# A change to a kernel

A Trainium2 kernel in Tile. Each change is traced through the code before it is run; then its result is given, and at the end why.

## The inputs

From the reference program:

~~~python
D_MODEL = 2048
BATCH = 1
SEQ = 256
DEPTH = 1
RET_HEADS = 4
RET_DV = D_MODEL // RET_HEADS
RET_DK = RET_DV // 2
RET_CHUNK = 256
RET_THETA = 10000.0
ATT_HEAD_DIM = 64
ATT_HEADS = D_MODEL // ATT_HEAD_DIM
ATT_KV_HEADS = ATT_HEADS // 8
WINDOW = 128
ATT_BLOCK = WINDOW
ROPE_THETA = 500000.0
ROPE_DIM = ATT_HEAD_DIM // 4
D_FF = ((-(-8 * D_MODEL // 3) + 255) // 256) * 256
DEEPNORM_ALPHA = (2.0 * DEPTH) ** 0.25
DEEPNORM_BETA = (8.0 * DEPTH) ** -0.25
LN_EPS = 1e-5
GN_EPS = 1e-5
kernel_name = 'hybrid_retention_swa_sink_deepnorm'
_drawn_inputs = setup_inputs
def setup_inputs(seed: int = 0) -> dict:
    key = jax.random.key(seed)
    ks = jax.random.split(key, 16)
    f32 = jnp.float32
    x = jax.random.normal(ks[0], (BATCH, SEQ, D_MODEL), f32)
    start = jax.random.randint(ks[1], (BATCH, 1), 0, 1024, dtype=jnp.int32)
    positions = start + jnp.arange(SEQ, dtype=jnp.int32)[None, :]
    sizes = _in_proj_sizes()
    scales = _in_proj_scales()
    seg_keys = jax.random.split(ks[2], len(sizes))
    w_in = jnp.concatenate(
        [jax.random.normal(sk, (DEPTH, D_MODEL, sz), f32) * (D_MODEL ** -0.5 * sc)
         for sk, sz, sc in zip(seg_keys, sizes, scales)], axis=-1)
    ret_gn_g = 1.0 + 0.02 * jax.random.normal(ks[3], (DEPTH, RET_HEADS * RET_DV), f32)
    ret_gn_b = 0.02 * jax.random.normal(ks[4], (DEPTH, RET_HEADS * RET_DV), f32)
    att_sinks = 0.5 * jax.random.normal(ks[5], (DEPTH, ATT_HEADS), f32)
    w_out = jax.random.normal(ks[6], (DEPTH, D_MODEL, D_MODEL), f32) * (D_MODEL ** -0.5 * DEEPNORM_BETA)
    ln1_g = 1.0 + 0.02 * jax.random.normal(ks[7], (DEPTH, D_MODEL), f32)
    ln1_b = 0.02 * jax.random.normal(ks[8], (DEPTH, D_MODEL), f32)
    w_gate = jax.random.normal(ks[9], (DEPTH, D_MODEL, D_FF), f32) * (D_MODEL ** -0.5 * DEEPNORM_BETA)
    w_up = jax.random.normal(ks[10], (DEPTH, D_MODEL, D_FF), f32) * (D_MODEL ** -0.5 * DEEPNORM_BETA)
    w_down = jax.random.normal(ks[11], (DEPTH, D_FF, D_MODEL), f32) * (D_FF ** -0.5 * DEEPNORM_BETA)
    ln2_g = 1.0 + 0.02 * jax.random.normal(ks[12], (DEPTH, D_MODEL), f32)
    ln2_b = 0.02 * jax.random.normal(ks[13], (DEPTH, D_MODEL), f32)
    return {'x': x, 'positions': positions, 'w_in': w_in, 'ret_gn_g': ret_gn_g,
            'ret_gn_b': ret_gn_b, 'att_sinks': att_sinks, 'w_out': w_out,
            'ln1_g': ln1_g, 'ln1_b': ln1_b, 'w_gate': w_gate, 'w_up': w_up,
            'w_down': w_down, 'ln2_g': ln2_g, 'ln2_b': ln2_b}
def setup_inputs(seed=0):
    import zlib
    import numpy as np
    out = dict(_drawn_inputs(seed))
    spreads = {}
    factors = {'ret_gn_g': 28.672,
     'ret_gn_b': 27.774,
     'att_sinks': 60.668,
     'ln1_g': 7.593,
     'ln1_b': 7.7,
     'ln2_g': 8.407,
     'ln2_b': 8.045}
    for name, (base, spread) in spreads.items():
        noise = np.random.default_rng([zlib.crc32(name.encode()), seed]).standard_normal(out[name].shape)
        drawn = base * np.exp(spread * noise) if base else spread * noise
        out[name] = jnp.asarray(drawn.astype(out[name].dtype))
    for name, factor in factors.items():
        out[name] = (out[name] * factor).astype(out[name].dtype)
    return out
~~~

## The kernel

This version passes the check below.

~~~python
import math
from contextlib import ExitStack
import numpy as np
import concourse.bass as bass
import concourse.tile as tile
from concourse import mybir
F32 = mybir.dt.float32
F32R = mybir.dt.float32r
I32 = mybir.dt.int32
AF = mybir.ActivationFunctionType
ALU = mybir.AluOpType
RIGHT = "right"
P = 128
SEQ = 256
DM = 2048
DFF = 5632
C = 512
KT = DM // P
KB = 4
KS = 4
HD = 64
NSPL = 3
NSPL0 = 3
NWARM = 2
AKD = 7
NQ = 3
NGEN = 3
PC = 2
NH = 32
NKV = 4
RH = 4
ALPHA = 2.0 ** 0.25
EPS = 1e-5
NEG = -3.0e38
TWO_PI = 2.0 * math.pi
PI_LO = 3.1415925
FREQ_HEX = (
    "0000803f6c176e3f906f5d3ffcf14d3fd1893f3fa723323f72ad253f69161a3fef4e0f3f8048053f32ebf73e5893e63e"
    "1572d63eaf71c73ef17db93e0f84ac3e9072a03e3039953ed3c88a3e6613813eb217703e014c5f3e16ad4f3eec25413e"
    "eea2333eea11273ef1611b3e4583103e4467063e9c00fa3d7183e83d793fd83dcd1ec93d0b0dbb3d3ef7ad3dc7cba13d"
    "427a963d6bf38b3d1d29823d451c723d702c613deb6b513d7fc5423d6f25353d5e79283d40b01c3d33ba113d7188073d"
    "811afc3cb777ea3cc010da3c88cfca3c7f9fbc3c886daf3ce327a33c03be973c8a208d3c2a41833c3025743ceb10633c"
    "7e2e533c8d68443c2cab363cdae3293c61011e3cbef3123c0eac083ced38fe3b3070ec3bf1e5db3be683cc3b5635be3b"
    "ffe6b03beb86a43b7d04993b2d508e3b905b843b7a32763b74f9643bdff4543b240f463b3434383b63512b3b58551f3b"
    "ed2f143b1ed2093bf42d003be86cee3a0bbfdd3ae63bce3a90cebf3a9763b23aeae8a53ab84d9a3a60828f3a5878853a"
    "3044783a1ee6663a11bf563a49b9473a88c0393afec12c3a2aac203ac36e153aa6fa0a3aba41013adf6df039259cdf39"
    "a1f7cf39416bc13969e3b339e24da739b8999b3926b79039849786395c5a7a39ead668391d8d58390267493932503b39"
    "ad352e39d805223943b01639a8250c39d55702392c73f238437de13817b7d1380000803fb093463ec8081a3d4ff7ee3b"
    "215db93af8c88f39c4105f38a7072d37"
)
NFR = 136
LINE = 32
NFL = 144
def _split_const(v, grid, parts):
    out = []
    for i in range(parts - 1):
        g = 2.0 ** grid[i]
        q = round(v / g) * g
        out.append(q)
        v -= q
    out.append(v)
    return out
INV2PI = 1.0 / TWO_PI
def _frac_scaled(e):
    from fractions import Fraction
    pi = Fraction(31415926535897932384626433832795028841971693993751, 10 ** 49)
    v = Fraction(2) ** e / (2 * pi)
    return v - round(v)
def _digits(e, g1, g2):
    v = _frac_scaled(e)
    s = 2.0 ** e
    out = []
    for g in (g1, g2):
        from fractions import Fraction
        q = Fraction(2) ** g
        d = round(v / q) * q
        out.append(float(d) / s)
        v -= d
    out.append(float(v) / s)
    return out
def layer_kernel(ctx, tc, a, out):
    nc = tc.nc
    PS = bass.MemoryType.PSUM
    const = ctx.enter_context(tc.tile_pool(name="const", bufs=1))
    edge = ctx.enter_context(tc.tile_pool(name="edge", bufs=1, side=RIGHT))
    edge.tile([P, LINE - 8], F32, name="edge")
    rawp = ctx.enter_context(tc.tile_pool(name="raw", bufs=3))
    spl = ctx.enter_context(tc.tile_pool(name="spl", bufs=NSPL))
    psc = ExitStack()
    psp = {}
    for nm, nb in (("acc", 4), ("tr", 2), ("mx", 2)):
        psp[nm] = psc.enter_context(tc.tile_pool(name=nm, bufs=nb, space=PS))
    def bank(kind, shape):
        if "all" in psp:
            return psp["all"].tile(shape, F32, name="bank")
        return psp[kind].tile(shape, F32, name=kind)
    small = ctx.enter_context(tc.tile_pool(name="small", bufs=4))
    bg = []
    class Job:
        def __init__(self, gen, deps=()):
            self.gen, self.deps, self.over = gen, list(deps), False
            bg.append(self)
        def ready(self):
            return all(d.over for d in self.deps)
        def step(self):
            try:
                next(self.gen)
            except StopIteration:
                self.over = True
                bg.remove(self)
    def pump(n):
        for _ in range(n):
            for j in [j for j in bg if j.ready()][:NGEN]:
                j.step()
    def drain():
        while bg:
            pump(1)
    class Chunk:
        def __init__(self, src, nk, lhs, done, sizes=None, order=None):
            self.src, self.nk, self.lhs, self.done = src, nk, lhs, done
            sizes = sizes or [KB] * (nk // KB)
            self.blocks = []
            self.steps = []
            k = 0
            for n in sizes:
                self.blocks.append((k, n))
                for i in range(0, n, KS):
                    m = min(KS, n - i)
                    self.steps.append((k + i, m, len(self.blocks) - 1, i))
                k += n
            ns = len(self.steps)
            self.order = order(ns) if order else [(i, (0, 1)) for i in range(ns)]
            self.raw = {}
            self.hl = {}
            self.uses = {}
            self.left = [nk, nk]
            for i, ts in self.order:
                self.uses[i] = self.uses.get(i, 0) + 1
            self.acc = [None, None]
        def slot(self, i):
            return ("spl", NSPL) if self.src is not None else ("spl0", NSPL0)
        def dma(self, b):
            k, n = self.blocks[b]
            if self.src is None:
                x_dma(b)
                self.raw[b] = xraw[b][:, :, SEQ:]
                return
            r = rawp.tile([P, KB, C], F32, name="raw")
            if n == KB:
                nc.sync.dma_start(out=r, in_=self.src[k // KB])
            else:
                o = k % KB
                nc.sync.dma_start(out=r[:, 0:n], in_=self.src[k // KB][:, o:o + n])
            self.raw[b] = r
        def cast(self, i):
            k, m, b, o = self.steps[i]
            r = self.raw[b][:, o:o + m]
            if self.src is None:
                h = ini.tile([P, max(XS), C], F32R, name="wh1", bufs=NSPL0)
                l = ini.tile([P, max(XS), C], F32R, name="wl1", bufs=NSPL0)
            else:
                h = spl.tile([P, KS, C], F32R, name="wh")
                l = spl.tile([P, KS, C], F32R, name="wl")
            nc.scalar.copy(out=h[:, 0:m], in_=r)
            nc.vector.tensor_sub(out=l[:, 0:m], in0=r, in1=h[:, 0:m].bitcast(F32))
            self.hl[i] = (h, l)
        def mm(self, i, ts):
            k0, m, _, _ = self.steps[i]
            wh, wl = self.hl[i]
            for j in range(m):
                k = k0 + j
                for t in ts:
                    if self.acc[t] is None:
                        self.acc[t] = bank("acc", [P, C])
                    st = self.left[t] == self.nk
                    self.left[t] -= 1
                    sp = self.left[t] == 0
                    xh, xl = self.lhs(k, t)
                    nc.tensor.matmul(self.acc[t], lhsT=xh, rhs=wh[:, j], start=st, stop=False)
                    nc.tensor.matmul(self.acc[t], lhsT=xh, rhs=wl[:, j], start=False, stop=False)
                    nc.tensor.matmul(self.acc[t], lhsT=xl, rhs=wh[:, j], start=False, stop=sp)
            self.uses[i] -= 1
            if not self.uses[i]:
                del self.hl[i]
                return 1
            return 0
        def finish(self, ts):
            for t in ts:
                if self.left[t] == 0:
                    self.done(self, t)
    class PairChunk:
        FORM = {"R": (("P1", "A11", 0), ("C11", "A12", 1), ("C12", "S4", 2)),
                "T": (("P5", "S1", 0), ("P7", "S3", 1), ("P6", "S2", 2), ("C21", "A22", 3))}
        def __init__(self, src, seq, lhs, lhs_s, mid, done):
            self.src, self.blocks, self.lhs, self.lhs_s, self.mid, self.done = src, seq, lhs, lhs_s, mid, done
            self.steps = []
            self.need = {}
            for b, (kind, kp) in enumerate(seq):
                for u in ("RT" if kind == "S" else "s"):
                    self.steps.append((u, kp, b))
                    for p, _ in self.parts(u, kp):
                        self.need[p] = self.need.get(p, 0) + 1
            self.order = [(i, (0, 1)) for i in range(len(self.steps))]
            self.left = dict(self.need)
            self.raw = {}
            self.hl = {}
            self.acc = {}
            self.at = 0
            self.last_s = max([i for i, st in enumerate(self.steps) if st[0] == "T"], default=-1)
        def parts(self, u, kp):
            if u == "s":
                out_ = []
                for j, (kk, c) in enumerate(((0, 1), (0, 0), (1, 0), (1, 1))):
                    for t in range(2):
                        out_.append((f"C{t + 1}{c + 1}", (j, 2 * kp + kk, t)))
                return out_
            return [(p, (j, x)) for p, x, j in self.FORM[u]]
        def slot(self, i):
            return ("sp2", 1) if self.steps[i][0] == "T" else ("spl", NSPL)
        def dma(self, b):
            r = rawp.tile([P, KB, C], F32, name="raw")
            nc.sync.dma_start(out=r, in_=self.src[self.blocks[b][1]])
            self.raw[b] = r
        def cast(self, i):
            u, kp, b = self.steps[i]
            r = self.raw[b]
            if u == "R":
                x = sc["tp"].tile([P, 4, C], F32, name="tsum")
                nc.vector.tensor_sub(out=x[:, 0:2], in0=r[:, 0:1].broadcast_to([P, 2, C]), in1=r[:, 1:4:2])
                nc.vector.tensor_sub(out=x[:, 2], in0=r[:, 1], in1=x[:, 1])
                nc.vector.tensor_sub(out=x[:, 3], in0=r[:, 2], in1=x[:, 2])
                self.tsum = x
            if u == "T":
                h = sc["sp2"].tile([P, KS, C], F32R, name="th")
                l = sc["sp2"].tile([P, KS, C], F32R, name="tl")
                r, h_, l_ = self.tsum, h, l
            else:
                h = spl.tile([P, KS, C], F32R, name="wh")
                l = spl.tile([P, KS, C], F32R, name="wl")
                h_, l_ = h, l
                if u == "R":
                    r, h_, l_ = r[:, 1:4], h[:, 0:3], l[:, 0:3]
            nc.scalar.copy(out=h_, in_=r)
            nc.vector.tensor_sub(out=l_, in0=r, in1=h_.bitcast(F32))
            self.hl[i] = (h, l)
        def mm(self, i, ts):
            u, kp, b = self.steps[i]
            wh, wl = self.hl.pop(i)
            for p, arg in self.parts(u, kp):
                j = arg[0]
                if u == "s":
                    xh, xl = self.lhs(arg[1], arg[2])
                elif arg[1][0] == "A":
                    xh, xl = self.lhs(2 * kp + int(arg[1][2]) - 1, int(arg[1][1]) - 1)
                else:
                    xh, xl = self.lhs_s(kp, int(arg[1][1]) - 1)
                if p not in self.acc:
                    self.acc[p] = bank("acc", [P, C])
                st = self.left[p] == self.need[p]
                self.left[p] -= 1
                sp = self.left[p] == 0
                nc.tensor.matmul(self.acc[p], lhsT=xh, rhs=wh[:, j], start=st, stop=False)
                nc.tensor.matmul(self.acc[p], lhsT=xh, rhs=wl[:, j], start=False, stop=False)
                nc.tensor.matmul(self.acc[p], lhsT=xl, rhs=wh[:, j], start=False, stop=sp)
            self.at = i
            return 1
        def finish(self, ts):
            if self.at == self.last_s:
                self.mid(self)
            if self.at == len(self.steps) - 1:
                self.done(self)
    LOOK_B = 3
    XB = 4
    class Stream:
        def __init__(self):
            self.steps = []
            self.casts = []
            self.blocks = []
            self.si = self.ci = self.bi = 0
            self.live = {}
            self.precast = {}
        def add(self, ch):
            nb = len(self.blocks)
            self.blocks += [(ch, b) for b in range(len(ch.blocks))]
            self.casts += [(ch, i, nb + st[2]) for i, st in enumerate(ch.steps)]
            self.steps += [(ch, i, ts) for i, ts in ch.order]
        def ahead(self):
            while True:
                cb = self.casts[min(self.ci, len(self.casts) - 1)][2]
                while self.bi < min(len(self.blocks), cb + LOOK_B):
                    ch, b = self.blocks[self.bi]
                    ch.dma(b)
                    self.bi += 1
                if self.ci >= len(self.casts):
                    return
                ch, i, _ = self.casts[self.ci]
                nm, cap = ch.slot(i)
                if self.live.get(nm, 0) >= cap:
                    return
                if self.ci in self.precast:
                    self.precast.pop(self.ci)()
                ch.cast(i)
                self.ci += 1
                self.live[nm] = self.live.get(nm, 0) + 1
        def run(self, upto, pieces):
            while self.si < upto:
                self.ahead()
                ch, i, ts = self.steps[self.si]
                self.live[ch.slot(i)[0]] -= ch.mm(i, ts)
                self.si += 1
                ch.finish(ts)
                pump(pieces)
    stream = Stream()
    jobs = {}
    NC0 = P + NFR
    cst = const.tile([P, LINE * -(-NC0 // LINE)], F32, name="cst")
    ident = cst[:, 0:P]
    freq = cst[:, P:NC0]
    halfpi = const.tile([P, LINE], F32, name="halfpi")[:, 0:1]
    nc.gpsimd.memset(halfpi, math.pi / 2)
    def bcast_cols(dram, c0, n):
        return dram[0:1, c0:c0 + n].broadcast_to([P, n])
    def split_evict(dst_h, dst_l, src):
        nc.scalar.copy(out=dst_h, in_=src)
        nc.vector.tensor_sub(out=dst_l, in0=src, in1=dst_h.bitcast(F32))
    def rsqrt(dst, var):
        t = small.tile([P, 1], F32, name="rs")
        nc.vector.tensor_scalar(out=t, in0=var, scalar1=EPS, scalar2=None, op0=ALU.add)
        nc.vector.reciprocal(out=t, in_=t)
        nc.scalar.activation(out=dst, in_=t, func=AF.Sqrt)
    inp = ExitStack()
    xp = inp.enter_context(tc.tile_pool(name="xp", bufs=1))
    msk = xp.tile([P, RH * 384 + 256], F32, name="msk")
    dmask = msk[:, 0:RH * 384].rearrange("p (h c) -> p h c", h=RH)
    bmask = msk[:, RH * 384:]
    sinks = xp.tile([P, NH], F32, name="sinks")
    cosr = xp.tile([P, 2, NFL], F32, name="cosr")[:, :, 0:NFR]
    sinr = xp.tile([P, 2, NFL], F32, name="sinr")[:, :, 0:NFR]
    sinn = xp.tile([P, 2, NFL], F32, name="sinn")[:, :, 0:NFR]
    xh = xp.tile([P, KT, SEQ], F32R, name="xh")
    xl = xp.tile([P, KT, SEQ], F32R, name="xl")
    att = xp.tile([P, 2, DM], F32, name="att")
    st_all = xp.tile([P, RH, 384], F32, name="st_all")
    kT = xp.tile([P, NKV, SEQ], F32, name="kT")
    kvt = xp.tile([P, 2, C], F32, name="kvt")
    isc = ExitStack()
    ini = isc.enter_context(tc.tile_pool(name="ini", bufs=1))
    warm = ini.tile([P, P + C], F32, name="warm")
    nc.gpsimd.memset(warm, 0.0)
    nc.scalar.copy(out=halfpi, in_=halfpi)
    for i in range(NWARM):
        wp = bank("tr", [P, C])
        nc.tensor.matmul(wp, lhsT=warm[:, 0:P], rhs=warm[:, P:P + C], start=True, stop=True)
    XS = [1, 1, 2, 2, 2, 2, 2, 2, 2]
    xraw = {}
    def x_dma(b):
        k = sum(XS[:b])
        r = ini.tile([P, max(XS), SEQ + C], F32, name="xraw", bufs=XB)
        nc.sync.dma_start(out=r[:, 0:XS[b]], in_=a["xw"][:, k:k + XS[b]])
        xraw[b] = r
        if b == 2:
            nc.scalar.dma_start(out=cst[:, 0:NC0], in_=a["consts"][:, 0:NC0])
            xraw["pos"] = ini.tile([P, LINE], I32, name="posi")[:, 0:2]
            nc.scalar.dma_start(out=xraw["pos"], in_=a["pos"])
    def x_cast(b):
        k = sum(XS[:b])
        ks = slice(k, k + XS[b])
        r = xraw[b][:, 0:XS[b], 0:SEQ]
        nc.scalar.copy(out=xh[:, ks], in_=r)
        nc.vector.tensor_sub(out=xl[:, ks], in0=r, in1=xh[:, ks].bitcast(F32))
    def lhs_x(k, t):
        return xh[:, k, t * P:(t + 1) * P], xl[:, k, t * P:(t + 1) * P]
    def tables():
        posi = xraw["pos"]
        posf = ini.tile([P, 2], F32, name="posf")
        nc.vector.tensor_copy(out=posf, in_=posi)
        ang = ini.tile([P, 2, NFR], F32, name="ang")
        for t in range(2):
            nc.vector.tensor_scalar(out=ang[:, t], in0=freq, scalar1=posf[:, t:t + 1], scalar2=None, op0=ALU.mult)
        yield
        SH = [P, 2, NFR]
        cur = ang
        digs = []
        for i, e in enumerate((20, 8, -4)):
            m = 1.5 * 2.0 ** (23 + e)
            d = ini.tile(SH, F32, name=f"dig{i}")
            nc.vector.tensor_scalar(out=d, in0=cur, scalar1=m, scalar2=m, op0=ALU.add, op1=ALU.subtract)
            nc.vector.tensor_sub(out=cur, in0=cur, in1=d)
            digs.append(d)
            yield
        c20 = _digits(20, -12, -24)
        c8 = _digits(8, -12, -24)
        c4 = _digits(-4, -18, -30)
        M0 = 1.5 * 2.0 ** 23
        hi = None
        tmp = ini.tile(SH, F32, name="ttmp")
        for i, cc in enumerate((c20, c8, c4)):
            t = ini.tile(SH, F32, name=f"th{i}")
            nc.vector.tensor_scalar(out=t, in0=digs[i], scalar1=cc[0], scalar2=None, op0=ALU.mult)
            nc.vector.tensor_scalar(out=tmp, in0=t, scalar1=M0, scalar2=M0, op0=ALU.add, op1=ALU.subtract)
            nc.vector.tensor_sub(out=t, in0=t, in1=tmp)
            if hi is None:
                hi = t
            else:
                nc.vector.tensor_add(out=hi, in0=hi, in1=t)
            yield
        nc.vector.tensor_scalar(out=tmp, in0=hi, scalar1=M0, scalar2=M0, op0=ALU.add, op1=ALU.subtract)
        nc.vector.tensor_sub(out=hi, in0=hi, in1=tmp)
        nc.vector.tensor_scalar(out=cur, in0=cur, scalar1=INV2PI, scalar2=None, op0=ALU.mult)
        for d, k in ((digs[1], c8[2]), (digs[0], c20[2]), (digs[2], c4[2]), (digs[2], c4[1]), (digs[1], c8[1]), (digs[0], c20[1])):
            nc.vector.scalar_tensor_tensor(out=cur, in0=d, scalar=k, in1=cur, op0=ALU.mult, op1=ALU.add)
            yield
        nc.vector.tensor_add(out=hi, in0=hi, in1=cur)
        yield
        nc.vector.tensor_scalar(out=tmp, in0=hi, scalar1=M0, scalar2=M0, op0=ALU.add, op1=ALU.subtract)
        nc.vector.tensor_sub(out=hi, in0=hi, in1=tmp)
        nc.vector.tensor_scalar(out=hi, in0=hi, scalar1=TWO_PI, scalar2=PI_LO, op0=ALU.mult, op1=ALU.min)
        nc.vector.tensor_scalar(out=hi, in0=hi, scalar1=-PI_LO, scalar2=None, op0=ALU.max)
        nc.vector.scalar_tensor_tensor(out=tmp, in0=hi, scalar=-1.0, in1=hi, op0=ALU.mult, op1=ALU.max)
        nc.scalar.activation(out=sinr, in_=hi, func=AF.Sin)
        nc.scalar.activation(out=sinn, in_=hi, func=AF.Sin, scale=-1.0)
        nc.scalar.activation(out=cosr, in_=tmp, func=AF.Sin, scale=-1.0, bias=halfpi)
        yield
    def rot_small(x16, t, n):
        sh = [P, n, 2, 8]
        t1 = ap_.tile([P, n, 2, 8], F32, name="ra")
        t2 = ap_.tile([P, n, 2, 8], F32, name="rb")
        cs = cosr[:, t, 128:136].unsqueeze(1).unsqueeze(1).broadcast_to(sh)
        sp = sinr[:, t, 128:136].unsqueeze(1).broadcast_to([P, n, 8])
        sn = sinn[:, t, 128:136].unsqueeze(1).broadcast_to([P, n, 8])
        nc.vector.tensor_mul(out=t1, in0=x16, in1=cs)
        nc.vector.tensor_mul(out=t2[:, :, 0], in0=x16[:, :, 1], in1=sn)
        nc.vector.tensor_mul(out=t2[:, :, 1], in0=x16[:, :, 0], in1=sp)
        nc.vector.tensor_add(out=x16, in0=t1, in1=t2)
    def transpose4(srcs):
        ps = bank("tr", [P, 4, P])
        for i, s in enumerate(srcs):
            nc.tensor.transpose(ps[:, i], s, ident)
        return ps
    def done_akv(ch, t):
        nc.scalar.copy(out=kvt[:, t], in_=ch.acc[t])
        if t:
            jobs["akv"] = Job(akv_bg())
    def akv_bg():
        for _ in range(AKD):
            yield
        for t in range(2):
            rot_small(kvt[:, t, 0:256].rearrange("p (h d) -> p h d", d=HD)[:, :, 0:16].rearrange("p h (a b) -> p h a b", a=2), t, NKV)
            kd = ap_.tile([P, NKV, 2, HD], F32, name="kd")
            kv_ = kvt[:, t, 0:256].rearrange("p (h d) -> p h d", d=HD)
            for u in range(2):
                nc.vector.tensor_copy(out=kd[:, :, u], in_=kv_)
            yield
            ps = transpose4([kd[:, g].rearrange("p a d -> p (a d)") for g in range(NKV)])
            yield
            nc.scalar.copy(out=kT[:, :, t * P:(t + 1) * P], in_=ps)
            yield
    def done_aq(ch, t, g):
        q = ap_.tile([P, C], F32, name="q", bufs=4)
        nc.scalar.copy(out=q, in_=ch.acc[t])
        Job(attention(g, t, q), [jobs["akv"]])
    def attention(g, t, q):
        rot_small(q.rearrange("p (h d) -> p h d", d=HD)[:, :, 0:16].rearrange("p h (a b) -> p h a b", a=2), t, 8)
        yield
        ps = transpose4([q[:, i * P:(i + 1) * P] for i in range(4)])
        yield
        qT = ap_.tile([P, 4, P], F32, name="qT")
        nc.scalar.copy(out=qT, in_=ps)
        yield
        nk = t + 1
        W = nk * P
        per = C // W
        sm = ap_.tile([P, 8, W], F32, name="sm")
        mx = small.tile([P, 8], F32, name="mx8")
        sums = small.tile([P, 8], F32, name="sums")
        mk = bmask[:, P:2 * P] if t == 0 else bmask
        for j in range(4 // per):
            sps = [bank("mx", [P, per, W]) for _ in range(2)]
            hs = [(j * 2 * per + 2 * i + u, u, i) for i in range(per) for u in range(2)]
            for h, u, i in hs:
                nc.tensor.matmul(sps[u][:, i], lhsT=qT[u * HD:(u + 1) * HD, h // 2], rhs=kT[u * HD:(u + 1) * HD, g, 0:W], start=True, stop=True)
            yield
            for h, u, i in hs:
                nc.vector.tensor_tensor_reduce(out=sm[:, h], in0=sps[u][:, i], in1=mk, scale=HD ** -0.5,
                                               scalar=sinks[:, g * 8 + h:g * 8 + h + 1],
                                               op0=ALU.add, op1=ALU.max, accum_out=mx[:, h:h + 1])
        es = small.tile([P, 8], F32, name="es")
        nc.vector.tensor_sub(out=es, in0=sinks[:, g * 8:g * 8 + 8], in1=mx)
        nm = small.tile([P, 8], F32, name="nm")
        nc.vector.tensor_scalar(out=nm, in0=mx, scalar1=-1.0, scalar2=None, op0=ALU.mult)
        nc.scalar.activation(out=es, in_=es, func=AF.Exp)
        for h in range(8):
            nc.scalar.activation(out=sm[:, h], in_=sm[:, h], func=AF.Exp, bias=nm[:, h:h + 1], accum_out=sums[:, h:h + 1])
            if h == 3:
                yield
        nc.vector.tensor_add(out=sums, in0=sums, in1=es)
        nc.vector.reciprocal(out=sums, in_=sums)
        yield
        po = bank("mx", [P, 8, HD])
        per = 4 // nk
        for j in range(8 // per):
            ps = transpose4([sm[:, j * per + i, b * P:(b + 1) * P] for i in range(per) for b in range(nk)])
            yield
            pT = ap_.tile([P, 4, P], F32, name="pT")
            nc.scalar.copy(out=pT, in_=ps)
            yield
            for i in range(per):
                h = j * per + i
                for b in range(nk):
                    nc.tensor.matmul(po[:, h], lhsT=pT[:, i * nk + b], rhs=kvt[:, b, 256 + g * HD:256 + (g + 1) * HD],
                                     start=b == 0, stop=b == nk - 1)
        yield
        nc.vector.tensor_mul(out=att[:, t, g * C:(g + 1) * C].rearrange("p (h d) -> p h d", d=HD), in0=po,
                             in1=sums.unsqueeze(2).broadcast_to([P, 8, HD]))
    rT = {}
    def done_rqk(ch, t, which, pair):
        if t == 0:
            rT[which] = ap_.tile([P, 4, SEQ], F32, name=f"r{which}T", bufs=1)
        dst = rT[which]
        r = ap_.tile([P, 2, 2, P], F32, name="rt", bufs=4)
        t2 = ap_.tile([P, 2, 2, P], F32, name="rt2", bufs=2)
        x = ch.acc[t].rearrange("p (h a d) -> p h a d", h=2, a=2)
        cs = cosr[:, t, 0:P].unsqueeze(1).unsqueeze(1).broadcast_to([P, 2, 2, P])
        sp = sinr[:, t, 0:P].unsqueeze(1).broadcast_to([P, 2, P])
        sn = sinn[:, t, 0:P].unsqueeze(1).broadcast_to([P, 2, P])
        nc.vector.tensor_mul(out=r, in0=x, in1=cs)
        nc.vector.tensor_mul(out=t2[:, :, 0], in0=x[:, :, 1], in1=sn)
        nc.vector.tensor_mul(out=t2[:, :, 1], in0=x[:, :, 0], in1=sp)
        nc.vector.tensor_add(out=r, in0=r, in1=t2)
        jobs[which, t] = Job(rqk_bg(dst, t, r))
        if which == "k" and t:
            jobs["sc", pair] = Job(scores(rT["q"], rT["k"], pair), [jobs[w, u] for w in "qk" for u in range(2)])
    def rqk_bg(dst, t, r):
        rf = r.rearrange("p h a d -> p (h a) d")
        ps = transpose4([rf[:, i] for i in range(4)])
        yield
        nc.scalar.copy(out=dst[:, :, t * P:(t + 1) * P], in_=ps)
        yield
    def scores(qT, kTt, pair):
        for i in range(2):
            h = pair * 2 + i
            ps = bank("mx", [P, 384])
            for d in range(2):
                nc.tensor.matmul(ps[:, 0:256], lhsT=kTt[:, i * 2 + d, 0:P], rhs=qT[:, i * 2 + d, :], start=d == 0, stop=d == 1)
            for d in range(2):
                nc.tensor.matmul(ps[:, 256:384], lhsT=kTt[:, i * 2 + d, P:SEQ], rhs=qT[:, i * 2 + d, P:SEQ], start=d == 0, stop=d == 1)
            yield
            nc.vector.tensor_mul(out=st_all[:, h], in0=ps, in1=dmask[:, h])
            yield
    sl = {}
    def done_rv(ch, t, j):
        if t == 0:
            v = gp.tile([P, 2, C], F32, name="v", bufs=1)
            gg = gp.tile([P, C], F32, name="gg")
            gb = gp.tile([P, C], F32, name="gb")
            nc.sync.dma_start(out=gg, in_=bcast_cols(a["gn_g"], j * C, C))
            nc.sync.dma_start(out=gb, in_=bcast_cols(a["gn_b"], j * C, C))
            y = gp.tile([P, 2, C], F32, name="y")
            sl[j] = (y, v, gg, gb)
        y, v, gg, gb = sl[j]
        nc.scalar.copy(out=v[:, t], in_=ch.acc[t])
        if t:
            jobs["y", j] = Job(inner(j, v, y, gg, gb), [jobs["sc", j // 2]])
    def inner(j, v, y, gg, gb):
        for t in range(2):
            ps = bank("mx", [P, C])
            nc.tensor.matmul(ps, lhsT=st_all[:, j, t * P:(t + 1) * P], rhs=v[:, 0], start=True, stop=t == 0)
            if t:
                nc.tensor.matmul(ps, lhsT=st_all[:, j, 256:384], rhs=v[:, 1], start=False, stop=True)
            yield
            bs = small.tile([P, 6], F32, name="bs")
            mv = small.tile([P, 2], F32, name="mv")
            rs = small.tile([P, 1], F32, name="rsd")
            nc.vector.bn_stats(out=bs, in_=ps)
            nc.vector.bn_aggr(out=mv, in_=bs)
            rsqrt(rs, mv[:, 1:2])
            yield
            nc.vector.tensor_scalar(out=y[:, t], in0=ps, scalar1=mv[:, 0:1], scalar2=rs, op0=ALU.subtract, op1=ALU.mult)
            nc.vector.tensor_mul(out=y[:, t], in0=y[:, t], in1=gg)
            yield
            nc.vector.tensor_add(out=y[:, t], in0=y[:, t], in1=gb)
            yield
    def gate(ch, t, j, kind):
        sg = gp.tile([P, C], F32, name="sg", bufs=4)
        nc.scalar.activation(out=sg, in_=ch.acc[t], func=AF.Sigmoid)
        if kind == "r":
            nc.vector.tensor_mul(out=sg, in0=sg, in1=ch.acc[t])
        sgs[t] = sg
        if t:
            jobs["y", j] = Job(gate_bg(j, kind, sl[j][0], list(sgs)), [jobs["y", j]])
    sgs = [None, None]
    def gate_bg(j, kind, y, sgs):
        cols = slice(j * C, (j + 1) * C)
        for t in range(2):
            if kind == "b":
                nc.vector.tensor_mul(out=sgs[t], in0=sgs[t], in1=att[:, t, cols])
                nc.vector.tensor_add(out=y[:, t], in0=y[:, t], in1=sgs[t])
                yield
                ps = transpose4([y[:, t, i * P:(i + 1) * P] for i in range(4)])
                yield
                tk = slice(t * P, (t + 1) * P)
                split_evict(mh[:, j * 4:j * 4 + 4, tk], ml[:, j * 4:j * 4 + 4, tk], ps)
                yield
            else:
                nc.vector.tensor_mul(out=y[:, t], in0=y[:, t], in1=sgs[t])
                yield
    win = a["w_in"]
    def inchunk(i, done):
        stream.add(Chunk([win[i - 1, b] for b in range(KT // KB)] if i else None, KT, lhs_x, done, sizes=None if i else XS))
    n = 0
    inchunk(n, done_akv); n += 1
    mark_0 = len(stream.steps) - 1
    for g in range(NKV):
        inchunk(n, lambda ch, t, g=g: done_aq(ch, t, g)); n += 1
    for pr in range(2):
        inchunk(n, lambda ch, t, pr=pr: done_rqk(ch, t, "q", pr)); n += 1
        inchunk(n, lambda ch, t, pr=pr: done_rqk(ch, t, "k", pr)); n += 1
    mark_a = len(stream.steps) + 3
    for j in range(4):
        inchunk(n, lambda ch, t, j=j: done_rv(ch, t, j)); n += 1
        inchunk(n, lambda ch, t, j=j: gate(ch, t, j, "a")); n += 1
        inchunk(n, lambda ch, t, j=j: gate(ch, t, j, "r")); n += 1
        inchunk(n, lambda ch, t, j=j: gate(ch, t, j, "b")); n += 1
    mark_b = len(stream.steps)
    sc = {}
    def lhs_m(k, t):
        return mh[:, k, t * P:(t + 1) * P], ml[:, k, t * P:(t + 1) * P]
    def stagger(keep):
        def f(ns):
            lo = range(ns - keep, ns)
            return [(i, (0, 1)) for i in range(ns - keep)] + [(i, (0,)) for i in lo] + [(i, (1,)) for i in lo]
        return f
    def stagger_first(keep):
        def f(ns):
            lo = range(keep)
            return [(i, (0,)) for i in lo] + [(i, (1,)) for i in lo] + [(i, (0, 1)) for i in range(keep, ns)]
        return f
    def norm(t):
        mv = small.tile([P, 2], F32, name="mv")
        rs = small.tile([P, 1], F32, name="rsd")
        nc.vector.bn_aggr(out=mv, in_=sc["stats"][:, t])
        rsqrt(rs, mv[:, 1:2])
        return mv, rs
    def ln(t, g, b, cols, mv, rs):
        z = sc["hres"][:, t, cols]
        nc.vector.scalar_tensor_tensor(out=z, in0=z, scalar=mv[:, 0:1], in1=g[:, cols], op0=ALU.subtract, op1=ALU.mult)
        nc.vector.scalar_tensor_tensor(out=z, in0=z, scalar=rs, in1=b[:, cols], op0=ALU.mult, op1=ALU.add)
    def ln1(t):
        hres, hh, hl = sc["hres"], sc["hh"], sc["hl"]
        mv, rs = norm(t)
        tk = slice(t * P, (t + 1) * P)
        for c in range(4):
            ln(t, gains["ln1_g"], gains["ln1_b"], slice(c * C, (c + 1) * C), mv, rs)
            ps = transpose4([hres[:, t, (c * 4 + i) * P:(c * 4 + i + 1) * P] for i in range(4)])
            split_evict(hh[:, c * 4:c * 4 + 4, tk], hl[:, c * 4:c * 4 + 4, tk], ps)
    def ln2(t):
        mv, rs = norm(t)
        for c in range(4):
            cols = slice(c * C, (c + 1) * C)
            ln(t, gains["ln2_g"], gains["ln2_b"], cols, mv, rs)
            (nc.scalar if c % 2 else nc.sync).dma_start(out=out[t * P:(t + 1) * P, cols], in_=sc["hres"][:, t, cols])
    def preload_sqrt():
        t = small.tile([P, 1], F32, name="rs")
        nc.scalar.activation(out=t, in_=halfpi, func=AF.Sqrt)
    def resid(ch, t, c, scale, stats):
        hres = sc["hres"]
        cols = slice(c * C, (c + 1) * C)
        nc.vector.scalar_tensor_tensor(out=hres[:, t, cols], in0=hres[:, t, cols], scalar=scale, in1=ch.acc[t], op0=ALU.mult, op1=ALU.add)
        if stats:
            nc.vector.bn_stats(out=sc["stats"][:, t, c], in_=hres[:, t, cols])
    def done_out(ch, t, c):
        if c == 2 and t == 1:
            preload_sqrt()
        resid(ch, t, c, ALPHA, True)
        if c == 3:
            ln1(t)
    for c in range(4):
        stream.add(Chunk([a["w_out"][c, b] for b in range(KT // KB)], KT, lhs_m, lambda ch, t, c=c: done_out(ch, t, c),
                         order=stagger(NSPL) if c == 3 else None))
    mark_c = len(stream.steps)
    def lhs_h(k, t):
        return sc["hh"][:, k, t * P:(t + 1) * P], sc["hl"][:, k, t * P:(t + 1) * P]
    pTs = {}
    sgf = {}
    def done_g(ch, t, c):
        if t == 0:
            sgf[c] = sc["fp"].tile([P, 2, C], F32, name="sg2", bufs=1)
        nc.scalar.activation(out=sgf[c][:, t], in_=ch.acc[t], func=AF.Silu)
    def done_u(ch, t, c):
        sg = sgf[c]
        nc.vector.tensor_mul(out=sg[:, t], in0=sg[:, t], in1=ch.acc[t])
        if t == 0:
            pTs[c] = (sc["pp"].tile([P, 4, SEQ], F32R, name="ph"), sc["pp"].tile([P, 4, SEQ], F32R, name="pl"))
        Job(u_bg(sg, t, *pTs[c]))
    def u_bg(sg, t, ph, pl):
        yield
        yield
        ps = transpose4([sg[:, t, i * P:(i + 1) * P] for i in range(4)])
        yield
        tk = slice(t * P, (t + 1) * P)
        split_evict(ph[:, :, tk], pl[:, :, tk], ps)
        yield
    def done_d(ch, t, half, c):
        if half == 2 and c == 2 and t == 1:
            preload_sqrt()
        resid(ch, t, c, 1.0 if half else ALPHA, half == 2)
        if half == 2 and c == 3:
            ln2(t)
    def lhs_s(kp, i):
        return sc["sh"][:, i, kp], sc["sl"][:, i, kp]
    def hsums():
        hh, hl = sc["hh"], sc["hl"]
        for kp in range(NQ):
            h2 = sc["tp"].tile([P, 2, 2, P], F32, name="s1")
            sm = sc["tp"].tile([P, 4, P], F32, name="vx")
            ks = slice(2 * kp, 2 * kp + 2)
            nc.vector.tensor_add(out=h2.rearrange("p k t c -> p k (t c)"), in0=hh[:, ks].bitcast(F32), in1=hl[:, ks].bitcast(F32))
            nc.vector.tensor_add(out=sm[:, 0], in0=h2[:, 0, 1], in1=h2[:, 1, 1])
            nc.vector.tensor_sub(out=sm[:, 1], in0=sm[:, 0], in1=h2[:, 0, 0])
            nc.vector.tensor_sub(out=sm[:, 2], in0=h2[:, 0, 1], in1=h2[:, 0, 0])
            nc.vector.tensor_sub(out=sm[:, 3], in0=h2[:, 1, 0], in1=sm[:, 1])
            split_evict(sc["sh"][:, :, kp], sc["sl"][:, :, kp], sm)
            yield
    ev = {}
    def mid_gu(ch):
        tp, acc = sc["tp"], ch.acc
        s1 = tp.tile([P, C], F32, name="s1")
        vx = tp.tile([P, C], F32, name="vx")
        w = tp.tile([P, C], F32, name="w")
        x5 = tp.tile([P, C], F32, name="x5")
        nc.scalar.copy(out=s1, in_=acc["P1"])
        nc.vector.tensor_add(out=vx, in0=s1, in1=acc["P6"])
        nc.vector.tensor_add(out=w, in0=vx, in1=acc["P5"])
        nc.vector.tensor_add(out=vx, in0=vx, in1=acc["P7"])
        nc.vector.tensor_add(out=x5, in0=vx, in1=acc["P5"])
        ev["t"] = (s1, vx, w, x5)
        flush()
    def flush():
        for arg in ev.pop("u", []):
            Job(u_bg(*arg))
    def done_gu(ch, f):
        acc = ch.acc
        s1, vx, w, x5 = ev["t"]
        sg = sc["fp"].tile([P, 2, C], F32, name="sg2", bufs=1)
        pTs[f] = (sc["pp"].tile([P, 4, SEQ], F32R, name="ph"), sc["pp"].tile([P, 4, SEQ], F32R, name="pl"))
        nc.vector.tensor_add(out=sg[:, 0], in0=s1, in1=acc["C11"])
        nc.scalar.activation(out=sg[:, 0], in_=sg[:, 0], func=AF.Silu)
        nc.vector.tensor_add(out=w, in0=w, in1=acc["C12"])
        nc.vector.tensor_add(out=sg[:, 1], in0=vx, in1=acc["C21"])
        nc.scalar.activation(out=sg[:, 1], in_=sg[:, 1], func=AF.Silu)
        nc.vector.tensor_mul(out=sg[:, 0], in0=sg[:, 0], in1=w)
        nc.vector.tensor_add(out=x5, in0=x5, in1=acc["C22"])
        nc.vector.tensor_mul(out=sg[:, 1], in0=sg[:, 1], in1=x5)
        ev["u"] = [(sg, t, *pTs[f]) for t in range(2)]
        if f + 1 in (4, 8, 11):
            flush()
    parts = ((0, 4), (4, 8), (8, 11))
    seq = []
    for kp in range(NQ):
        seq += [("S", kp), ("s", NQ + kp)]
    seq += [("s", kp) for kp in range(2 * NQ, KT // 2)]
    for part, (f0, f1) in enumerate(parts):
        for f in range(f0, f1):
            if f == 0:
                stream.add(Chunk([a["w_gu0"][0, b] for b in range(KT // KB)], KT, lhs_h, lambda ch, t: done_g(ch, t, 0),
                                 order=stagger_first(NSPL)))
                mark_d = len(stream.steps)
                stream.add(Chunk([a["w_gu0"][1, b] for b in range(KT // KB)], KT, lhs_h, lambda ch, t: done_u(ch, t, 0)))
                mark_u = len(stream.steps)
            else:
                stream.add(PairChunk([a["w_gu"][f - 1, kp] for kp in range(KT // 2)], seq, lhs_h, lhs_s, mid_gu,
                                     lambda ch, f=f: done_gu(ch, f)))
        if part == 2:
            mark_e = len(stream.steps)
        nk = (f1 - f0) * 4
        def lhs_p(k, t, f0=f0):
            ph, pl = pTs[f0 + k // 4]
            return ph[:, k % 4, t * P:(t + 1) * P], pl[:, k % 4, t * P:(t + 1) * P]
        for c in range(4):
            stream.add(Chunk([a["w_down"][c, f0 + b] for b in range(nk // KB)], nk, lhs_p, lambda ch, t, part=part, c=c: done_d(ch, t, part, c),
                             order=stagger(NSPL) if part == 2 and c == 3 else None))
    i = 0
    for b, n in enumerate(XS):
        stream.precast[i] = lambda b=b: x_cast(b)
        i += -(-n // KS)
    jobs["tab"] = Job(tables())
    stream.run(mark_0, PC)
    drain()
    tc.keep_in_program_order(nc.sync.dma_start(out=msk, in_=a["consts"][:, NC0:]))
    tc.keep_in_program_order(nc.sync.dma_start(out=sinks, in_=a["sinks"]))
    isc.close()
    asc = ExitStack()
    ap_ = asc.enter_context(tc.tile_pool(name="ap", bufs=2, side=RIGHT))
    stream.run(mark_a, PC)
    drain()
    asc.close()
    msc = ExitStack()
    mp = msc.enter_context(tc.tile_pool(name="mp", bufs=1, side=RIGHT))
    mh = mp.tile([P, KT, SEQ], F32R, name="mh")
    ml = mp.tile([P, KT, SEQ], F32R, name="ml")
    gsc = ExitStack()
    gp = gsc.enter_context(tc.tile_pool(name="gp", bufs=2, side=RIGHT))
    stream.run(mark_b, PC)
    drain()
    gsc.close()
    inp.close()
    fsc = ctx.enter_context(ExitStack())
    fp = fsc.enter_context(tc.tile_pool(name="fp", bufs=2))
    hp = fsc.enter_context(tc.tile_pool(name="hp", bufs=1))
    gsc = ExitStack()
    gn = gsc.enter_context(tc.tile_pool(name="gn", bufs=1))
    sc["fp"] = fp
    sc["hres"] = hp.tile([P, 2, DM], F32, name="hres")
    sc["hh"] = hp.tile([P, KT, SEQ], F32R, name="hh")
    sc["hl"] = hp.tile([P, KT, SEQ], F32R, name="hl")
    sc["sh"] = hp.tile([P, 4, NQ, P], F32R, name="sh")
    sc["sl"] = hp.tile([P, 4, NQ, P], F32R, name="sl")
    sc["stats"] = hp.tile([P, 2, 4, 8], F32, name="stats1")[:, :, :, 0:6]
    nc.sync.dma_start(out=sc["hres"], in_=a["x"].rearrange("(t p) d -> p t d", p=P))
    gains = {}
    for nm in ("ln1_g", "ln1_b"):
        gains[nm] = gn.tile([P, DM], F32, name=nm)
        nc.sync.dma_start(out=gains[nm], in_=bcast_cols(a[nm], 0, DM))
    stream.run(mark_d, PC)
    gsc.close()
    msc.close()
    ppc = ctx.enter_context(ExitStack())
    sc["pp"] = ppc.enter_context(tc.tile_pool(name="pp", bufs=4, side=RIGHT))
    sc["tp"] = ppc.enter_context(tc.tile_pool(name="tp", bufs=1, side=RIGHT))
    sc["sp2"] = ppc.enter_context(tc.tile_pool(name="sp2", bufs=1, side=RIGHT))
    Job(hsums())
    stream.run(mark_u, PC)
    drain()
    psc.close()
    p8 = ctx.enter_context(tc.tile_pool(name="p8", bufs=8, space=PS, reuse_waits="tile"))
    psp["all"] = p8
    sc["stats"] = hp.tile([P, 2, 4, 8], F32, name="stats2")[:, :, :, 0:6]
    stream.run(mark_e, PC)
    for nm, tg in (("ln2_g", "hh"), ("ln2_b", "hl")):
        gains[nm] = hp.tile([P, DM], F32, name=tg)
        nc.sync.dma_start(out=gains[nm], in_=bcast_cols(a[nm], 0, DM))
    stream.run(len(stream.steps), PC)
    drain()
def _consts():
    fr = np.frombuffer(bytes.fromhex("".join(FREQ_HEX)), dtype="<f4")
    ident = np.eye(P, dtype=np.float32)
    lg = np.log(1.0 - np.exp2(-5.0 - np.arange(RH))).astype(np.float32).astype(np.float64)
    m = np.arange(P)[:, None]
    c = np.arange(SEQ)[None, :]
    d = c - m
    dec = np.where(d[None] >= 0, np.exp(lg[:, None, None] * np.maximum(d, 0)[None]), 0.0)
    dec = (dec.astype(np.float32) * np.float32((DM // RH // 2) ** -0.5))
    dec = np.concatenate([dec, dec[:, :, :P]], axis=2)
    q = np.arange(P)[:, None]
    k = np.arange(2 * P)[None, :]
    dist = q + P - k
    band = np.where((dist >= 0) & (dist < P), 0.0, NEG).astype(np.float32)
    return np.ascontiguousarray(np.concatenate(
        [ident, np.broadcast_to(fr, (P, NFR)), dec.transpose(1, 0, 2).reshape(P, -1), band], axis=1).astype(np.float32))
def _blocks(w):
    k, n = w.shape
    return np.ascontiguousarray(w.reshape(k // C, KB, P, n // C, C).transpose(3, 0, 2, 1, 4))
def _pairs(w0, w1):
    k, n = w0.shape
    w = np.stack([w0, w1]).reshape(2, k // (2 * P), 2, P, n // C, C)
    w = w.transpose(4, 1, 3, 2, 0, 5).reshape(n // C, k // (2 * P), P, 4, C)
    return np.ascontiguousarray(w[:, :, :, [1, 0, 2, 3]])
def _in_cols():
    order = [np.arange(8192, 8704)]
    order += [np.arange(6144 + g * C, 6144 + (g + 1) * C) for g in range(NKV)]
    for pr in range(2):
        order += [np.arange(pr * C, (pr + 1) * C), np.arange(1024 + pr * C, 1024 + (pr + 1) * C)]
    for j in range(4):
        for base in (2048, 8704, 4096, 10752):
            order.append(np.arange(base + j * C, base + (j + 1) * C))
    return np.concatenate(order)
def kernel(**inputs):
    import concourse.bacc as bacc
    from concourse.bass_utils import run_bass_kernel_spmd
    g = {k: np.asarray(v) for k, v in inputs.items()}
    x = np.ascontiguousarray(g["x"][0])
    w_in = g["w_in"][0][:, _in_cols()]
    arrays = {
        "x": x,
        "xw": np.ascontiguousarray(np.concatenate([x.T, w_in[:, :C]], axis=1).reshape(KT, P, SEQ + C).transpose(1, 0, 2)),
        "pos": np.ascontiguousarray(g["positions"][0].reshape(2, P).T),
        "consts": _consts(),
        "sinks": np.ascontiguousarray(np.broadcast_to(g["att_sinks"], (P, NH))),
        "w_in": _blocks(w_in[:, C:]),
        "w_out": _blocks(g["w_out"][0]),
        "w_gu0": _blocks(np.concatenate([g["w_gate"][0][:, :C], g["w_up"][0][:, :C]], axis=1)),
        "w_gu": _pairs(g["w_gate"][0][:, C:], g["w_up"][0][:, C:]),
        "w_down": _blocks(g["w_down"][0]),
        "gn_g": g["ret_gn_g"], "gn_b": g["ret_gn_b"],
        "ln1_g": g["ln1_g"], "ln1_b": g["ln1_b"],
        "ln2_g": g["ln2_g"], "ln2_b": g["ln2_b"],
    }
    nc = bacc.Bacc("TRN2", target_bir_lowering=False, num_devices=1)
    aps = {n: nc.dram_tensor("in_" + n, v.shape, mybir.dt.from_np(v.dtype), kind="ExternalInput").ap() for n, v in arrays.items()}
    out = nc.dram_tensor("out_h", (SEQ, DM), F32, kind="ExternalOutput").ap()
    with tile.TileContext(nc) as tc:
        with ExitStack() as ctx:
            layer_kernel(ctx, tc, aps, out)
    r = run_bass_kernel_spmd(nc, [{"in_" + n: v for n, v in arrays.items()}], core_ids=[0])
    return r.results[0]["out_h"].reshape(1, SEQ, DM)
~~~

## The check

Each version is built for the chip and then run in the instruction-level simulator with its race detector on. The run must end, and the outputs must be finite and agree with the reference within bounds. A version can fail by a data race, a semaphore race, a deadlock, NaN or inf, wrong values, a read of memory that it has not written, or a refusal by the build. The simulator fills memory that was never written with NaN and refuses most reads of bytes that still belong to an earlier tile. Tile gives a tile its slot at its first write; tiles of one tag take their slots in the order in which the code first writes them, while other ready work may be reordered; a deadlock over slots is found when the kernel is built.

## Change 1, to the kernel above

~~~diff
--- before.py
+++ after.py
@@ -21,8 +21,8 @@
 HD = 64
 NSPL = 3
 NSPL0 = 3
-NWARM = 2
-AKD = 7
+NWARM = 3
+TD = 14
 NQ = 3
 NGEN = 3
 PC = 2
@@ -351,6 +351,8 @@
     for i in range(NWARM):
         wp = bank("tr", [P, C])
         nc.tensor.matmul(wp, lhsT=warm[:, 0:P], rhs=warm[:, P:P + C], start=True, stop=True)
+    wp = bank("tr", [P, C])
+    nc.tensor.matmul(wp[:, 0:SEQ], lhsT=warm[:, 0:P], rhs=warm[:, P:P + SEQ], start=True, stop=True)
     XS = [1, 1, 2, 2, 2, 2, 2, 2, 2]
     xraw = {}
     def x_dma(b):
@@ -360,7 +362,7 @@
         xraw[b] = r
         if b == 2:
             nc.scalar.dma_start(out=cst[:, 0:NC0], in_=a["consts"][:, 0:NC0])
-            xraw["pos"] = ini.tile([P, LINE], I32, name="posi")[:, 0:2]
+            xraw["pos"] = xp.tile([P, LINE], I32, name="posi")[:, 0:2]
             nc.scalar.dma_start(out=xraw["pos"], in_=a["pos"])
     def x_cast(b):
         k = sum(XS[:b])
@@ -371,19 +373,26 @@
     def lhs_x(k, t):
         return xh[:, k, t * P:(t + 1) * P], xl[:, k, t * P:(t + 1) * P]
     def tables():
+        for _ in range(TD):
+            yield
+        room = att.rearrange("p t d -> p (t d)")
+        at = [0]
+        def take():
+            v = room[:, at[0]:at[0] + 2 * NFL].rearrange("p (t d) -> p t d", t=2)[:, :, 0:NFR]
+            at[0] += 2 * NFL
+            return v
         posi = xraw["pos"]
-        posf = ini.tile([P, 2], F32, name="posf")
+        posf = xp.tile([P, LINE], F32, name="posf")[:, 0:2]
         nc.vector.tensor_copy(out=posf, in_=posi)
-        ang = ini.tile([P, 2, NFR], F32, name="ang")
+        ang = take()
         for t in range(2):
             nc.vector.tensor_scalar(out=ang[:, t], in0=freq, scalar1=posf[:, t:t + 1], scalar2=None, op0=ALU.mult)
         yield
-        SH = [P, 2, NFR]
         cur = ang
         digs = []
         for i, e in enumerate((20, 8, -4)):
             m = 1.5 * 2.0 ** (23 + e)
-            d = ini.tile(SH, F32, name=f"dig{i}")
+            d = take()
             nc.vector.tensor_scalar(out=d, in0=cur, scalar1=m, scalar2=m, op0=ALU.add, op1=ALU.subtract)
             nc.vector.tensor_sub(out=cur, in0=cur, in1=d)
             digs.append(d)
@@ -393,9 +402,9 @@
         c4 = _digits(-4, -18, -30)
         M0 = 1.5 * 2.0 ** 23
         hi = None
-        tmp = ini.tile(SH, F32, name="ttmp")
+        tmp = take()
         for i, cc in enumerate((c20, c8, c4)):
-            t = ini.tile(SH, F32, name=f"th{i}")
+            t = take()
             nc.vector.tensor_scalar(out=t, in0=digs[i], scalar1=cc[0], scalar2=None, op0=ALU.mult)
             nc.vector.tensor_scalar(out=tmp, in0=t, scalar1=M0, scalar2=M0, op0=ALU.add, op1=ALU.subtract)
             nc.vector.tensor_sub(out=t, in0=t, in1=tmp)
@@ -409,7 +418,7 @@
         nc.vector.tensor_scalar(out=cur, in0=cur, scalar1=INV2PI, scalar2=None, op0=ALU.mult)
         for d, k in ((digs[1], c8[2]), (digs[0], c20[2]), (digs[2], c4[2]), (digs[2], c4[1]), (digs[1], c8[1]), (digs[0], c20[1])):
             nc.vector.scalar_tensor_tensor(out=cur, in0=d, scalar=k, in1=cur, op0=ALU.mult, op1=ALU.add)
-            yield
+        yield
         nc.vector.tensor_add(out=hi, in0=hi, in1=cur)
         yield
         nc.vector.tensor_scalar(out=tmp, in0=hi, scalar1=M0, scalar2=M0, op0=ALU.add, op1=ALU.subtract)
@@ -440,10 +449,8 @@
     def done_akv(ch, t):
         nc.scalar.copy(out=kvt[:, t], in_=ch.acc[t])
         if t:
-            jobs["akv"] = Job(akv_bg())
+            jobs["akv"] = Job(akv_bg(), [jobs["tab"]])
     def akv_bg():
-        for _ in range(AKD):
-            yield
         for t in range(2):
             rot_small(kvt[:, t, 0:256].rearrange("p (h d) -> p h d", d=HD)[:, :, 0:16].rearrange("p h (a b) -> p h a b", a=2), t, NKV)
             kd = ap_.tile([P, NKV, 2, HD], F32, name="kd")
@@ -653,12 +660,28 @@
             ln(t, gains["ln1_g"], gains["ln1_b"], slice(c * C, (c + 1) * C), mv, rs)
             ps = transpose4([hres[:, t, (c * 4 + i) * P:(c * 4 + i + 1) * P] for i in range(4)])
             split_evict(hh[:, c * 4:c * 4 + 4, tk], hl[:, c * 4:c * 4 + 4, tk], ps)
+    CP = 1
     def ln2(t):
         mv, rs = norm(t)
+        if t:
+            cols = slice(CP * C, (CP + 1) * C)
+            g, b, zg, ps = gains["ln2_g"], gains["ln2_b"], sc["zg"], bank("acc", [P, C])
+            nm = small.tile([P, 1], F32, name="rsn")
+            nc.vector.tensor_scalar(out=nm, in0=mv[:, 0:1], scalar1=-1.0, scalar2=None, op0=ALU.mult)
+            dg = sc["dg"]
+            nc.scalar.activation(out=dg[:, 0], in_=ident, func=AF.Copy, scale=rs)
+            nc.scalar.activation(out=dg[:, 1], in_=dg[:, 0], func=AF.Copy, scale=nm)
+            nc.tensor.matmul(ps, lhsT=ident, rhs=b[:, cols], start=True, stop=False)
+            nc.tensor.matmul(ps, lhsT=dg[:, 0], rhs=zg, start=False, stop=False)
+            nc.tensor.matmul(ps, lhsT=dg[:, 1], rhs=g[:, cols], start=False, stop=True)
+            nc.scalar.copy(out=sc["hres"][:, t, cols], in_=ps)
+            nc.scalar.dma_start(out=out[t * P:(t + 1) * P, cols], in_=sc["hres"][:, t, cols])
         for c in range(4):
+            if t and c == CP:
+                continue
             cols = slice(c * C, (c + 1) * C)
             ln(t, gains["ln2_g"], gains["ln2_b"], cols, mv, rs)
-            (nc.scalar if c % 2 else nc.sync).dma_start(out=out[t * P:(t + 1) * P, cols], in_=sc["hres"][:, t, cols])
+            (nc.scalar if c == 3 and not t else nc.sync).dma_start(out=out[t * P:(t + 1) * P, cols], in_=sc["hres"][:, t, cols])
     def preload_sqrt():
         t = small.tile([P, 1], F32, name="rs")
         nc.scalar.activation(out=t, in_=halfpi, func=AF.Sqrt)
@@ -704,6 +727,8 @@
         if half == 2 and c == 2 and t == 1:
             preload_sqrt()
         resid(ch, t, c, 1.0 if half else ALPHA, half == 2)
+        if half == 2 and c == CP and t == 1:
+            nc.vector.tensor_mul(out=sc["zg"], in0=sc["hres"][:, t, c * C:(c + 1) * C], in1=gains["ln2_g"][:, c * C:(c + 1) * C])
         if half == 2 and c == 3:
             ln2(t)
     def lhs_s(kp, i):
@@ -785,7 +810,6 @@
         i += -(-n // KS)
     jobs["tab"] = Job(tables())
     stream.run(mark_0, PC)
-    drain()
     tc.keep_in_program_order(nc.sync.dma_start(out=msk, in_=a["consts"][:, NC0:]))
     tc.keep_in_program_order(nc.sync.dma_start(out=sinks, in_=a["sinks"]))
     isc.close()
@@ -839,6 +863,8 @@
     for nm, tg in (("ln2_g", "hh"), ("ln2_b", "hl")):
         gains[nm] = hp.tile([P, DM], F32, name=tg)
         nc.sync.dma_start(out=gains[nm], in_=bcast_cols(a[nm], 0, DM))
+    sc["zg"] = hp.tile([P, C], F32, name="sh")
+    sc["dg"] = hp.tile([P, 2, P], F32, name="sl")
     stream.run(len(stream.steps), PC)
     drain()
 def _consts():
~~~

### Trace

1. Hunks, in order.
   - `NWARM` 2→3; `AKD` replaced by `TD = 14`.
   - One more warm matmul: a "tr" bank, columns 0:256.
   - `posi` moves from `ini` to `xp`.
   - `tables()` idles 14 yields, takes its scratch from `att`, puts `posf` in `xp`, and merges six yields into one.
   - `akv_bg` loses its delay and depends on `jobs["tab"]`.
   - `ln2` for t=1 computes column block 1 on the PE, from `zg`, `dg`, a bank and a new `small` tag "rsn"; output queues change.
   - `done_d` fills `zg`.
   - `drain()` after `mark_0` goes.
   - `zg` and `dg` take the `hp` tags "sh" and "sl".

2. Warm matmuls. `rhs=warm[:, P:P + SEQ]` reads columns 128..383 of a 640-column tile that `memset(warm, 0.0)` fills. Four unread "tr" tiles rotate over two banks, all PE writes, each with `start=True`. Later users of "tr" are transposes that write the whole bank before it is read. Closed.

3. Does a suspended `tables()` touch `ini` after `isc.close()`? Chunk 0 has 9 steps (`XS` has nine entries), so `mark_0` = 8. Steps 0..7 pump 2 each, 16 in all: 14 idle, the 15th makes `posf` and `ang`, the 16th the first digit. The rest follows the close. Its operands are `posi` and `posf` (xp), `freq` and `halfpi` (const), `take()` views (att) and `cosr`/`sinr`/`sinn` (xp), with none in `ini`. The last chunk-0 cast precedes the close: with `NSPL0` = 3, the `ahead()` calls before steps 5 and 6 have made casts 7 and 8. `posi` is loaded at `b == 2`, long before pump 15. Closed.

4. Does the scratch fit, and who else uses `att`? Takes: ang, three digits, tmp, three t = 8 × 288 = 2304 of 4096 columns. Each view reads only 136 of 144 columns, all written first. The next writer of `att` is attention's final `tensor_mul`, in a job that waits for `jobs["akv"]`, which waits for `jobs["tab"]`. The three Sin activations reading `hi` and `tmp` are therefore traced earlier, and the dependency tracking orders that write after them. The gate reads `att` after `drain()` at `mark_a`, when all eight blocks have been overwritten. Closed.

5. Are the tables written before use? Yields: 14+1+3+3+1+1+1 = 24, so the job ends on pump 25. Step n gives pumps 2n+1 and 2n+2, so that is in step 12. `akv` takes pumps 26..32. The first `done_rqk` reads `cosr` at step 28. `rot_small` runs only in akv and attention. Closed.

6. Does the shifted schedule jam a tag? Attention takes 12 pumps for t=0 and 17 for t=1, three at once. Starts: A, B, C at 33; D, E at 45; F at 50; G at 57; H at 62..78.
   - "q", 4 slots: q5 and q6 appear at step 20 (after pump 40), and q1 and q2 are transposed at 34. q7 and q8 appear at step 24 (after pump 48), with q3 transposed at 34 and q4 at 46. Free.
   - "rt", 4 slots: the first four are transposed at 67, 69, 70 and 72; the fifth appears at step 36, before pump 73. Free.

7. The one-slot `rqT`: the second pair's transposes are traced at pump 73 and their copy at 74, while pair 0's scores run from 75 on. That copy must wait for both score heads, holding one "tr" bank. Does H still need "tr"? H's third transposes come at 73, just before, and its fourth at 75. The third's bank is freed by H's copy at pump 74, so the fourth takes that bank, H's `po` completes, and scores get the other "mx" bank, then reuse it after the multiply. The next rqk transposes take H's bank after its copy. No cycle forms.

8. Space. Left base: cst 1152, halfpi 128, raw 24576, spl 49152, small 9 tags × 4 × 32 = 1152; sum 76160. xp: 74240 + 256 = 74496. In the gate phase the right side has mp 32768, gp 28672 and edge 96. Total 212192 against about 208 KiB; the previous total was 211808. A 128-byte padding of `small` would have put the passing kernel over about 208 KiB, so 32 bytes is the reading consistent with it. Attention phase: 76160 + 74496 + 59392 + 96 = 210144. Both fit, the first with about 600 bytes left.

9. Ends of the "sh" and "sl" tiles. `mark_e` stands after all PairChunks, so every `lhs_s` read is traced before `zg` and `dg` are declared. Sizes 2048 and 1024 lie under 6144. First write of `zg`: `done_d` at half 2, c 1, t 1, after `mark_e`, when `gains["ln2_g"]` exists. `dg` is written in `ln2(1)` before its matmuls. Closed.

10. Arithmetic of the PE block. `dg[:, 0]` = diag(rs), `dg[:, 1]` = diag(−mean·rs). The sum is b + rs·z·g − mean·rs·g, which equals `ln`. `hres` block 1 is final when `zg` is formed, since half 2 is the last part and `resid` precedes the multiply. The group has `start` on its first matmul only and owns a whole bank of 512 fp32. All operands are F32 in SBUF, as in the attention matmuls. The Trainium skill says the scale of an ACTIVATE may be a [128,1] pointer operand; whether Copy restricts it is not stated there beyond special operand handling, so a small doubt stays. `scalar.copy` from PSUM into `hres` is legal, and that block's statistics were taken earlier.

11. Output. For t=1, block 1 goes out on the scalar queue and blocks 0, 2, 3 on sync; `continue` skips block 1 only. For t=0 all four are sent. No element is missed or written twice. DMAs on different queues are unordered, but their destinations are disjoint.

12. Weighing. No certain fault was found. The riskiest new access is the tables' scratch in `att`, closed by `Job(akv_bg(), [jobs["tab"]])` together with attention's dependency on akv. Residual risks are the space margin of about 600 bytes and the pointer scale on Copy. The forecast is a pass.

Verdict before the run: it passes the check (chance of passing: 85 in 100).

### Result

The version deadlocked.

~~~text
DeadlockException: Deadlock detected!
Tile sm_724 (needed by I-794, InstCustomDveAnt from kernel.py::491) is waiting for a slot of tag 'sm' (without tag= or offset=, a tile's tag is its name) of pool 'ap' (bufs=2); all of that tag's slots are held by sm_702, sm_715.
Tile mx_788 (needed by I-790, InstMatmult from kernel.py::488) is waiting for a slot of tag 'mx' (without tag= or offset=, a tile's tag is its name) of pool 'mx' (bufs=2); all of that tag's slots are held by mx_727, mx_728.
Tile q_1171 (needed by I-1172, InstTensorCopy from kernel.py::467) is waiting for a slot of tag 'q' (without tag= or offset=, a tile's tag is its name) of pool 'ap' (bufs=4); all of that tag's slots are held by q_1169, q_629, q_924, q_926.
Tile rt_1952 (needed by I-1954, InstTensorTensor from kernel.py::533) is waiting for a slot of tag 'rt' (without tag= or offset=, a tile's tag is its name) of pool 'ap' (bufs=4); all of that tag's slots are held by rt_1452, rt_1458, rt_1716, rt_1722.
Tile acc_1992 (needed by I-1993, InstMatmult from kernel.py::179) is waiting for a slot of tag 'acc' (without tag= or offset=, a tile's tag is its name) of pool 'acc' (bufs=4); all of that tag's slots are held by acc_1769, acc_1773, acc_1988, acc_971.
Tile wh_2036 (needed by I-2038, InstTensorCopy from kernel.py::164) is waiting for a slot of tag 'wh' (without tag= or offset=, a tile's tag is its name) of pool 'spl' (bufs=3); all of that tag's slots are held by wh_1874, wh_1921, wh_1982.
Tile raw_2040 (needed by I-2041, InstDMACopy from kernel.py::150) is waiting for a slot of tag 'raw' (without tag= or offset=, a tile's tag is its name) of pool 'raw' (bufs=3); all of that tag's slots are held by raw_1878, raw_1925, raw_1986.
If the tiles on a line above must be live at the same time, raise bufs= for their tag or give some of them another tag.
  line 927, in kernel: with tile.TileContext(nc) as tc:
~~~

## Trying a fix

The message shows a cycle among attention jobs A, B, C, which now start together at pump 33. At pump 36 all have `sps`. At 37 A and B write `sm` (sm_702, sm_715); B's second matmuls need mx_788, but C's mx_727, mx_728 await its reduce into sm_724. A cannot finish: C's first `transpose4`, pump 39, precedes A's second, pump 41, in "tr", and reads sm_724. The q, rt, acc, wh, raw lines likely follow. Before, `AKD = 7` put akv's work at pumps 24..30 and A, B at 31, C at 33. `TD = 14` with `[jobs["tab"]]` makes that 26..32. The repair must restore the two-pump stagger; a third `sm`, 8192 bytes, would exceed the space of about 208 KiB. The table delay alone supplies it.

~~~diff
--- before.py
+++ after.py
@@ -23,5 +23,5 @@
 NSPL0 = 3
 NWARM = 3
-TD = 14
+TD = 12
 NQ = 3
 NGEN = 3
~~~

With 12 idle yields the tables end on pump 23, akv runs 24..30, and A and B start at 31 with C at 33, exactly the passing kernel's schedule for every later "sm", "mx", "tr", "q" and "rt" tile. The first table work moves to pump 13, after the `b == 2` loads, and no operand is in `ini`. Space is unchanged. The remaining risk is a fault hidden at the end, in `ln2`: the Copy scale or the reused "sh" and "sl" slots. Chance of passing: 89 in 100.

The patched version passed the check.

The message names the "sm" and "mx" waits; the "tr" link is read from the code, since no line of the message names that tag. The run confirms that two fewer idle yields remove the cycle; the patched version was not run on a chip. The patch cures the fault and gives up two of the 14 idle pumps. "The repair must restore the two-pump stagger" is too strong: it must remove the cycle, and the old offset is one sufficient order. The protection still hangs on `TD`, since `sm` keeps two slots under `NGEN = 3`.

## Why change 1 failed

The deciding rule is Tile's stated behaviour: tiles of one tag are first written in code order, so a first write that is blocked, for want of a slot or of its input, also holds back every later tile of its tag.

Before the change A and B began two pumps ahead of C. B's second score round was then traced before C's scores. A's second transposes came in the same pump as C's first, but ahead of them, so A could release its `sm` slot to C.

On a chip. The build stops while the instructions are being ordered, so no program exists and nothing reaches a chip.

The trace in hindsight. Step 6 went wrong. It wrote "Starts: A, B, C at 33" and tested only "q" and "rt". It never tested "sm" (`bufs=2` by the pool's setting) against three simultaneous jobs, nor the two "mx" banks that each score round takes. It also treated a traced pump as the time at which a slot is freed.

Laying out pumps 4, 5, 7 and 9 of the three jobs, beside the same pumps of the earlier kernel, would have shown the lost offset.

Step 7's "No cycle forms" speaks of the one-slot `rqT`, and the message does not contradict it. Step 12's "No certain fault was found" inherits the omission: it ranked the `att` scratch as the riskiest access and missed the changed job timing. The patched version passed with that scratch unchanged.

To carry over. When a change to delays, dependencies or drains moves the start of interleaved jobs, list first writes per tag, pump by pump, for every tag those jobs share. Check that for each first write that needs a slot, at least one holder can release its slot without waiting on that write, whether through the order within a tag or through a slot of another tag.
